# A change to a kernel

A Trainium2 kernel in raw Bass. Each change is traced through the code before it is run; then its result is given, and at the end why.

## The inputs

From the reference program:

~~~python
D_MODEL = 1024
BATCH = 1
SEQ = 512
DEPTH = 2
CHUNK = 64
SB_HEADS = 4
SB_HEAD_DIM = 64
SB_BLOCK = 128
GDN_HEADS = 4
GDN_HEAD_DIM = 128
GDN_CONV = 4
SC_WIDTH = 256
SC_CONV = 3
D_FF = 2816
PLE_DIM = 256
LN_EPS = 1e-5
NORM_EPS = 1e-6
ALPHA = (2 * DEPTH) ** 0.25
BETA = (8 * DEPTH) ** -0.25
SB_WIDTH = SB_HEADS * SB_HEAD_DIM
GDN_WIDTH = GDN_HEADS * GDN_HEAD_DIM
MIX_WIDTH = SB_WIDTH + GDN_WIDTH + SC_WIDTH
OFF_SB = 3 * SB_WIDTH
OFF_GDN_QKV = OFF_SB + 3 * GDN_WIDTH
OFF_GDN_Z = OFF_GDN_QKV + GDN_WIDTH
OFF_GDN_A = OFF_GDN_Z + GDN_HEADS
OFF_GDN_B = OFF_GDN_A + GDN_HEADS
IN_COLS = OFF_GDN_B + 3 * SC_WIDTH
HEAD_DIM = 128
N_MEM_TOK = 256
MEM_HEADS = 4
MEM_W = MEM_HEADS * HEAD_DIM
A_GROUPS = ((128, 1), (512, 4), (2048, 16))
N_A_GROUPS = len(A_GROUPS)
A_HEADS = 8
A_W = A_HEADS * HEAD_DIM
B_Q_HEADS = 8
B_KV_HEADS = 2
B_GROUP = B_Q_HEADS // B_KV_HEADS
B_W = B_Q_HEADS * HEAD_DIM
B_KV_W = B_KV_HEADS * HEAD_DIM
MIX_W = A_W
BRANCH_W = MIX_W + MEM_W
def setup_inputs(seed=0):
    out = dict(first_inputs(seed))
    for name, value in second_inputs(seed + 1).items():
        if name != "x":
            out[name + "_2"] = value
    return out
def setup_inputs(seed=0):
    import zlib
    import numpy as np
    out = dict(_drawn_inputs(seed))
    spreads = {}
    factors = {'gdn_norm_w': 8.0,
     'ple_b_gate': 8.0,
     'norm_g_2': 8.0,
     'mem_norm_g_2': 8.0,
     'mem_qn_g_2': 8.0,
     'mem_kn_g_2': 8.0,
     'qn_a_2': 8.0,
     'kn_a_2': 8.0,
     'qn_b_2': 8.0,
     'kn_b_2': 8.0}
    for name, (base, spread) in spreads.items():
        noise = np.random.default_rng([zlib.crc32(name.encode()), seed]).standard_normal(out[name].shape)
        drawn = base * np.exp(spread * noise) if base else spread * noise
        out[name] = __import__('jax').numpy.asarray(drawn.astype(out[name].dtype))
    for name, factor in factors.items():
        out[name] = (out[name] * factor).astype(out[name].dtype)
    return out
~~~

## The kernel

This version passes the check below. Parts that the changes do not touch are left out, as marked.

~~~python
from collections import namedtuple
from contextlib import ExitStack, contextmanager
import numpy as np
import concourse.bass as bass
from concourse import mybir
P = 128
S = 512
D = 1024
DC = D // P
DEPTH = 2
FF = 2816
FFC = FF // P
# ... lines 13 to 74 left out
    at, u = {}, 0
# ... lines 76 to 85 left out
BASE = unit_bases()
def build(nc, T):
    g = Chip()
    with ExitStack() as ctx:
        at = [(nc.sbuf_base + 31) // 32 * 32]
# ... lines 91 to 97 left out
        g.raw, _ = place("raw", (P, RING, UNIT), F32)
        g.wh, _ = place("w_hi", (P, RING, UNIT), F32R)
        g.wl, _ = place("w_lo", (P, RING, UNIT), F32R)
        g.Y, _ = place("Y", (P, DC, S), F32)
        g.XH, _ = place("x_hi", (P, DC, S), F32R)
        g.XL, _ = place("x_lo", (P, DC, S), F32R)
        g.T, squares = place("T", (P, 7, S), F32)
        g.SQ, _ = place("square_parts", (P, 2, S), F32R, squares)
        g.vec, _ = place("vec", (P, N_VEC), F32)
        g.mat, _ = place("mat", (P, N_MAT, P), F32)
        g.small, _ = place("small", (P, 16, 16), F32)
        g.ones, _ = place("ones_r", (P, P), F32R)
        g.suffix, _ = place("suffix_r", (P, P), F32R)
        arena = at[0]
        g.HH, _ = place("h_hi", (P, FFC, S), F32R)
        g.HL, _ = place("h_lo", (P, FFC, S), F32R)
        assert at[0] <= nc.sbuf_usable_end, (at[0], nc.sbuf_usable_end)
        end = at[0]
        def over(name, shape, dt, kib):
            t, off = place(name, shape, dt, arena + kib * 1024)
            assert off + int(np.prod(shape[1:])) * (2 if dt == BF16 else 4) <= end, name
            return t
        g.CV = over("conv_qkv", (P, 12, S), F32, 0)
        g.PR = over("proj_rest", (P, 16, S), F32, 24)
        g.AB = over("ab", (P, S), F32, 56)
        g.VT = over("sb_v_tok", (P, 4, 256), F32, 58)
        g.ZS = over("sb_z", (P, 2, 1280), F32, 62)
        g.SP = over("sb_softplus", (P, 2, 1280), F32, 72)
        g.SPL = over("sb_softplus_lo", (P, 2, 1280), F32R, 72)
        g.SPH = over("sb_softplus_hi", (P, 1280), F32R, 82)
        g.M = over("delta_m", (P, 4, S), F32, 32)
        g.E = over("delta_e", (P, 4, S), F32, 40)
        g.DD = over("delta_d", (P, 4, 2 * P), F32, 52)
        g.XS = over("delta_x", (P, 2, 2, P), F32, 56)
        g.EA = over("delta_ea", (P, 2, 2 * P), F32, 58)
        g.C = over("delta_c", (P, 2, S), F32, 60)
        g.QKM = over("delta_qk", (P, 4, S), F32, 64)
        g.KD = over("delta_k", (P, 4, S), F32, 72)
        g.EG = over("delta_eg", (P, 4, S), F32, 80)
        g.ST = over("delta_state", (P, 2, S), F32, 32)
        g.SD = over("delta_decayed", (P, S), F32, 60)
        g.VN = over("delta_vnew", (P, S), F32, 36)
        g.TM = over("delta_tmp", (P, S), F32, 38)
        g.PT_ = over("ple_p", (P, 2, S), F32, 0)
        g.PH = over("ple_hi", (P, 2, S), F32R, 4)
        g.PL = over("ple_lo", (P, 2, S), F32R, 8)
        g.PP = over("ple_proj", (P, 2, S), F32, 12)
        g.VV = over("v_tok", (P, 3, 4, S), F32, 0)
        g.QR = over("qk", (P, 2, 6, S), F32, 24)
        g.O = over("o", (P, 12, S), F32, 48)
        g.MASK = over("masks", (P, NT, 768), BF16, 72)
        g.ROPE = over("rope", (P, 2, S), F32, 78)
        g.RS = over("rstd", (P, 2, S), F32, 82)
        g.TR = over("rope_partner", (P, S), F32, 86)
        g.OH = over("o_hi", (P, 12, S), F32R, 0)
        g.OL = over("o_lo", (P, 12, S), F32R, 24)
        g.MEM = over("mem", (P, DC, N_MEM), F32, 60)
        g.NH = tuple(over(f"norm_hi{i}", (P, DC, N_MEM), F32R, k) for i, k in enumerate((68, 24)))
        g.NL = tuple(over(f"norm_lo{i}", (P, DC, N_MEM), F32R, k) for i, k in enumerate((76, 32)))
        g.MH = over("mem_hi", (P, DC, N_MEM), F32R, 56)
        g.ML = over("mem_lo", (P, DC, N_MEM), F32R, 64)
        g.MK = over("mem_k", (P, 4, N_MEM), F32, 48)
        g.MV = over("mem_v", (P, 2, S), F32, 52)
        g.MQ = over("mem_q", (P, 4, S), F32, 56)
        g.G = over("gate", (P, 12, S), F32, 24)
        g.OHM = over("mem_o_hi", (P, 4, S), F32R, 72)
        g.BV = over("b_v", (P, 4, 256), F32, 0)
        g.BK = over("b_k", (P, 2, S), F32, 4)
        g.BQ = over("b_q", (P, 8, S), F32, 8)
        g.ps = ctx.enter_context(nc.psum_tensor("ps", [P, 8, S], F32))
# ... lines 168 to 174 stand in the diff
            ab_t gates_in gates_out g_done gcol_mm gcol_done ug_done gb_mm eg_done kd_in so_done egc_done
            xzero_done ea_done dec_in dec_out kk_mm m_done kt_done kd_done vt_done vb_done c_done xmat_done xcopy_done ymat_done turn_done dcopy_done
            e_done qdec_done ks_done r_done vn_mm vn_done o_mm ogate_done ds_mm s_done osq_done oss_mm osr_done
            value_mm rope_read memhi_done memlo_done qraw_done qsq_done sqhi_done sqlo_done ones_done qss_mm qrs_done qk_done vcopy_done
            s_mm smax_done p_done pn_done pt_mm ptc_done o_mm2 o_done gate_done silu_g_done gout_done ohi_done olo_done proj_copied
            sort_in sort_out rms_done""".split()
        g.s = namedtuple("Semaphores", names)(*(ctx.enter_context(nc.semaphore(n)) for n in names))
        g.x_landed = [ctx.enter_context(nc.semaphore(f"x_landed{j}")) for j in range(DC)]
        g.raw_landed = [ctx.enter_context(nc.semaphore(f"raw_landed{i}")) for i in range(RING)]
        block = ctx.enter_context(nc.Block())
        block.sync(lambda sp: sync_program(nc, sp, g, T))
        block.gpsimd(lambda pool: pool_program(nc, pool, g, T))
        block.scalar(lambda act: act_program(nc, act, g, T))
        block.vector(lambda dve: dve_program(nc, dve, g, T))
        block.tensor(lambda pe: pe_program(nc, pe, g, T))
Unit = namedtuple("Unit", "kind u t r mid")
Sum = namedtuple("Sum", "r width")
Pair = namedtuple("Pair", "r")
Group = namedtuple("Group", "e0 n k")
R_MEM, E_MEM, ARENA_LANDED = (0, 56), (0, 48), (2, 3)
R_A, E_A, R_B, E_B = 8, 16, 64, 64
V_MEM, V_A, V_B = (0, 26), 2, 28
N_TILES_ATT = (48, 96)
LAST_GROUPS = (Group(E_MEM[1], 48, 49), Group(E_MEM[1], 48, 50))
OUT_ORDER = (tuple(range(12)), (8, 9, 10, 11, 0, 1, 2, 3, 4, 5, 6, 7))
AHEAD, AHEAD_GATE = 4, 4
OUT_BANKS = (0, 1, 2, 3, 6, 7, 4, 5)
def ahead_of(op):
    return op.t - AHEAD_GATE if isinstance(op, Unit) and op.kind == "gate" and op.t >= AHEAD_GATE else None
def out_hi(g, i, t):
    return g.OHM[:, t, :] if i and t < AHEAD else g.OH[:, t, :]
def silu_count(i, t):
    return 12 * i + t + 1 - (AHEAD if i else 0)
def memory_rest(i, groups):
    u0, r0 = BASE["AB"][i], R_MEM[i]
    ops = [Pair(r0)] + [Unit("mem_k", u0 + 4 + t, t, r0 + t, None) for t in range(2, 4)] + [Pair(r0 + 2)]
    for t in range(4):
        mid = groups.pop(0) if t >= 2 and groups else None
        ops.append(Unit("mem_q", u0 + 8 + t, t, r0 + 4 + t, mid))
        if t >= 1 and groups:
            ops.append(groups.pop(0))
        ops.append(Sum(r0 + 4 + t, S))
    return ops
def plan_a():
    groups = [Group(0, 16, k) for k in range(18)]
    ops = memory_rest(0, [])
    u = BASE["A"] + U_MEM
    for half in range(2):
        for t in range(12):
            mid = None
            if half and t in (1, 2, 3) and groups:
                mid = groups.pop(0)
            ops.append(Unit("a_v", u, 12 * half + t, None, mid))
            u += 1
            if groups:
                ops.append(groups.pop(0))
        for hd in range(4):
            for t in range(6):
                r = R_A + 24 * half + 6 * hd + t
                ops.append(Unit("a_qk", u, t, r, None))
                u += 1
                if groups and (hd == 0 or t in (1, 2, 4, 5)):
                    ops.append(groups.pop(0))
                ops.append(Sum(r, S))
            if hd == 0:
                groups = [Group(E_A + 16 * half, 16, k) for k in range(18)]
# ... lines 241 to 246 left out
def plan_b():
    groups = [Group(E_MEM[1], 48, k) for k in range(51)]
    ops = memory_rest(1, groups)
    u = BASE["B"] + U_MEM
# ... lines 251 to 282 left out
    at = 1024 + S * (e % 3)
# ... lines 284 to 294 left out
    return r + 1 - sum(f <= r for f in FAST)
def square_cols(r, width):
    return slice(r % 2 * N_MEM, r % 2 * N_MEM + N_MEM) if width == N_MEM else slice(0, width)
def normed(g, r):
    if r in range(R_MEM[0], R_MEM[0] + 8) or r in range(R_MEM[1], R_MEM[1] + 8):
        t = r % 8
        return g.MK[:, t, :] if t < 4 else g.MQ[:, t - 4, :]
    if r < R_MEM[1]:
        return g.QR[:, (r - R_A) // 6 % 2, (r - R_A) % 6, :]
    return g.BK[:, r - R_B, :] if r < R_B + 2 else g.BQ[:, r - R_B - 2, :]
V_SB, V_CONV, V_SC, V_Z = 1, 7, 19, 25
SB_START, SB_STEP = 5, 4
V_VT, V_GATES, V_SBO = 7, 8, 24
V_QKN, V_DECAY, V_TURN = 20, 23, 25
OUT_BANK = (5, 6, 7, 3)
def qk_tiles(v):
    return range(3 * (v - V_QKN), min(3 * (v - V_QKN) + 3, 8)) if V_QKN <= v < V_DECAY else ()
def mix_bank(v):
    return v % 4 if v < SB_START else 3 + (v - SB_START) % 3
def sb_head(v, lag):
    h, rest = divmod(v - SB_START - lag, SB_STEP)
    return h if rest == 0 and 0 <= h < HEADS else None
def sb_out(g, t):
    return g.T[:, (6, 0)[t], :]
SB_OFF = (0, 512, 1024, 896)
SB_LEN = (512, 384, 256, 128)
def mixer_norm(l):
    return 4 * l + 1
def blocks(x, lev, side):
    return x.rearrange("p (q two b) -> p q two b", two=2, b=2 ** lev)[:, :, side, :]
def packed(x, lev):
    return x.rearrange("p (q b) -> p q b", b=2 ** lev)
SUMS = DC - 1
HALF = S // 2
HALVES = (slice(0, HALF), slice(HALF, S))
LAST = DC - 1
def late(n):
    return (6, 7) if n % 2 else (7,)
def early(n):
    return DC - len(late(n))
EARLY_AT = [sum(early(m) for m in range(n)) for n in range(9)]
LATE_AT = [sum(2 * len(late(m)) for m in range(n)) for n in range(9)]
SUM_AT = [sum(8 if m % 2 else 7 for m in range(n)) for n in range(9)]
SQ_AT = [sum(10 if m % 2 else 9 for m in range(n)) for n in range(9)]
Y_TAIL = EARLY_AT[8]
def y_early(n, j):
    return EARLY_AT[n] + j + 1
def y_late(n, half, j):
    return LATE_AT[n] + half * len(late(n)) + late(n).index(j) + 1
def summed(n, j, half=0):
    return SUM_AT[n] + j + 1 + (half if j in late(n) else 0)
def squared(n, j, half=0):
    return SQ_AT[n] + j + 1 + (half * len(late(n)) if j in late(n) else 0)
def stat(n, half, which):
    return 4 * n + 2 * half + which + 1
def by_half(n, half, j):
    return 16 * n + 8 * half + j + 1
def x_split(q, half, j):
    return j + 1 if q == 0 else 8 + 16 * (q - 1) + 8 * half + j + 1
LATE_BANK = {0: {(7, 0): 7, (7, 1): 3}, 1: {(6, 0): 7, (7, 0): 4, (6, 1): 3, (7, 1): 5},
             3: {(6, 0): 2, (7, 0): 3, (6, 1): 4, (7, 1): 5}}
STAT_BANK = {0: (4, 7), 1: (6, 3), 3: (6, 4)}
SLOT_BANK = {0: (5, 6), 1: (4, 7), 3: (7, 3)}
def norm_kind(n):
    return n % 4 if n % 2 else 0
# ... lines 360 to 365 stand in the diff
X_PARTS = (HALVES, (slice(0, S),))
X_EARLY = (0, 4)
SQUARE_SLOTS = ((2, 3, 4, 0, 1), (2, 3, 4))
VALUE_BANK = ((1, 5), (6, 7))
def rms_bank(g, i, part):
    if i == 0:
        return g.ps[:, 2, HALVES[part]], norm_bank(g, 7, part)[1], (norm_slot(g, 7, 0), norm_slot(g, 7, 1))
    return g.ps[:, 2, :], g.ps[:, 3, :], (g.ps[:, 4, :], g.ps[:, 5, :])
def key_out(g, i, t):
    return g.ps[:, 0, t * N_MEM:(t + 1) * N_MEM] if i == 0 else g.ps[:, t, 0:N_MEM]
def rms_square(g, i, part, j):
    return g.T[:, SQUARE_SLOTS[i][j % len(SQUARE_SLOTS[i])], X_PARTS[i][part]]
def rsq(i, part, j):
    return 16 * i + 8 * part + j + 1
def rsum(i, part, j):
    return 16 * i + 8 * part + j + 1 if i == 0 else 16 + j - 2
def gate_unit(u0, j):
    return u0 + j + (0, 0, 0, 1, 1, 2, 2, 2)[j]
PROJ_UNIT = (3, 6)
def sync_program(nc, sp, g, T):
    s = g.s
    w = T["weights"]
    def load(k, u, wait):
        src = w[u, :, :]
        if wait is not None:
            sp.wait_ge(s.lo_ready, wait)
        sp.dma_start(g.raw[:, k, :], src).then_inc(g.raw_landed[k], 16)
    for u in range(RING):
        load(u, u, None)
        for j in range(4 * u, 4 * u + 4) if u < 2 else ():
            sp.dma_start(g.Y[:, j, :], T["x_t"][:, j, :]).then_inc(g.x_landed[j], 16)
    sp.dma_start(g.vec[:, :], T["vecs"]).then_inc(s.const_landed, 16)
    sp.dma_start(g.mat[:, :, :], T["mats"]).then_inc(s.const_landed, 16)
    sp.dma_start(g.MEM[:, :, :], T["mem_t"]).then_inc(s.mem_landed, 16)
    with sp.Fori(1, N_UNITS // RING) as i:
        for k in range(RING):
            src = w[bass.ds(sp.snap(i * RING + k), 1), :, :].rearrange("a p n -> p (a n)")
            sp.wait_ge(s.lo_ready, i * RING + (k - RING + 1))
            sp.dma_start(g.raw[:, k, :], src).then_inc(g.raw_landed[k], 16)
    for u in range(N_UNITS // RING * RING, N_UNITS):
        load(u % RING, u, u - RING + 1)
    for n, j in enumerate(OUT_BANKS):
        sp.wait_ge(s.y_done, Y_TAIL + 8 + n + 1)
        sp.dma_start(T["out"][:, j, :], g.Y[:, j, :]).then_inc(s.out_landed, 16)
    sp.wait_ge(s.out_landed, 16 * DC)
def pool_program(nc, pool, g, T):
    s = g.s
    def low(k, ready):
        pool.wait_ge(s.hi_ready, ready)
        for part in (slice(0, UNIT // 2), slice(UNIT // 2, UNIT)):
            ins = pool.tensor_tensor(g.wl[:, k, part], g.raw[:, k, part], g.wh[:, k, part], ALU.subtract)
        ins.then_inc(s.lo_ready, 1)
    def low_many(u0, u1):
        u = u0
        while u < u1:
            loops = (u1 - u) // RING if u % RING == 0 else 0
            if loops > 1:
                with pool.Fori(u // RING, u // RING + loops) as i:
                    for k in range(RING):
                        low(k, i * RING + (k + 1))
                u += loops * RING
# ... lines 427 to 438 stand in the diff
            pool.wait_ge(s.eg_done, 4 * m + n + 1)
            pool.wait_ge(s.kk_mm, 4 * m + n + 1)
# ... lines 441 to 446 stand in the diff
            at = BASE["AB"][i] + (8, 6)[i]
            square_low(R_MEM[i] + r, N_MEM)
        for op in PLANS[i]:
            if isinstance(op, Unit) and op.r is not None and op.r not in FAST:
                low_many(at, op.u + 4)
                at = op.u + 4
                square_low(op.r, N_MEM if op.kind == "mem_k" else S)
    low_many(at, N_UNITS)
def act_program(nc, act, g, T):
    s, ps, flat = g.s, g.ps, g.flat
    link = Link(act, s.act_link)
    fn = nc.scalar.activation
    eps_ffn, eps_ln, eps_rms, one = (g.small[:, 15, k:k + 1] for k in range(4))
    def vec(name, k, n=1):
        return g.vec[:, VEC[name][0] + k:VEC[name][0] + k + n]
    def log_exp_tables():
        act.preload_act_table_set("natural_log_exp_and_others")
    def hi(u0, i=0):
        k = u0 % RING
        if u0 >= N_UNITS:
            return
        act.wait_ge(g.raw_landed[k], i * 16 + 16 * (u0 // RING + 1))
        if u0 >= RING:
            act.wait_ge(s.unit_done, i * RING + (u0 - RING + 1))
        fn(g.wh[:, k, :], g.raw[:, k, :], ACT.Copy).then_inc(s.hi_ready, 1)
    def hi_many(u0, n):
        loops = n // RING
        if loops > 1:
            with act.Fori(0, loops) as i:
                for k in range(RING):
                    hi(u0 + RING + k, i)
        else:
            loops = 0
        for k in range(loops * RING, n):
            hi(u0 + RING + k)
    def square(n, j, half=None):
        cols = slice(0, S) if half is None else HALVES[half]
        if j >= 2:
            act.wait_ge(s.sqsum_done, summed(n, j - 2))
        if half is None:
            act.wait_ge(s.y_done, y_early(n, j))
        else:
            act.wait_ge(s.ylate_done, y_late(n, half, j))
        fn(g.T[:, 2 + j % 2, cols], g.Y[:, j, cols], ACT.Square).then_inc(s.sq_done, 1)
    def inv_sqrt(out, src, scale, eps, sem):
        link(fn(out, src, ACT.Ln, scale=scale, bias=eps))
        fn(out, out, ACT.Exp, scale=-0.5).then_inc(sem, 1)
    def mean_square(n, half):
        act.wait_ge(s.stat_done, stat(n, half, 1))
        total, _ = norm_bank(g, n, half)
        fn(g.T[:, 0, HALVES[half]], total, ACT.Square, scale=1.0 / D).then_inc(s.mean_sq, 1)
    def deviation(n, half, eps):
        act.wait_ge(s.var_done, 2 * n + half + 1)
        _, rstd = norm_bank(g, n, half)
        log = g.T[:, 5, HALVES[half]]
        link(fn(log, g.T[:, 6, HALVES[half]], ACT.Ln, bias=eps))
        act.wait_ge(s.centre_done, by_half(n, half, 1))
        fn(rstd, log, ACT.Exp, scale=-0.5).then_inc(s.std_done, 1)
    def x_rstd(i, part):
        total, rstd, _ = rms_bank(g, i, part)
        log = g.T[:, 5, X_PARTS[i][part]]
        act.wait_ge(s.rsum_done, rsum(i, part, DC - 1))
        link(fn(log, total, ACT.Ln, scale=1.0 / D, bias=eps_rms))
        fn(rstd, log, ACT.Exp, scale=-0.5).then_inc(s.std_done, 1)
    def norm(n, eps, units, gates=None, middle=None):
        if n == 0:
            act.wait_ge(s.const_landed, 32)
            fn(g.ones[:, :], g.mat[:, M_ONES, :], ACT.Copy).then_inc(s.ones_done, 1)
            fn(g.suffix[:, :], g.mat[:, M_SUFFIX, :], ACT.Copy).then_inc(s.ones_done, 1)
        units = list(units)
        def next_unit():
            if units:
                hi(units.pop(0))
        def late_part(half):
            for j in late(n):
                if gates is not None:
                    gates(j, half)
                if half == 0 and j == late(n)[0] and n % 4 == 3:
                    square(n, 5)
            for j in late(n):
                square(n, j, half)
        late_part(0)
        mean_square(n, 0)
        next_unit()
        deviation(n, 0, eps)
        for half in range(2):
            cols = HALVES[half]
            for j in range(DC):
                z, shift = norm_slot(g, n, j), vec("ln_b", 8 * n + j)
                act.wait_ge(s.norm_done, by_half(n, half, j))
                if n == 7:
                    if j >= 5:
                        act.wait_ge(s.rsum_done, rsum(0, half, j - 5))
                    fn(rms_square(g, 0, half, j), z, ACT.Square, bias=shift).then_inc(s.rsq_done, 1)
                else:
                    fn(g.XH[:, j, cols], z, ACT.Identity, bias=shift).then_inc(s.xhi_done, 1)
                fn(g.Y[:, j, cols], z, ACT.Identity, bias=shift).then_inc(s.x_done, 1)
                if n == 7 and half:
                    if j == 2:
                        x_rstd(0, 0)
                    if j == 3:
                        next_unit()
                if half == 0:
                    if j == 1:
                        next_unit()
                    if j == 3:
                        late_part(1)
                        next_unit()
                    if j == 5:
                        mean_square(n, 1)
                    if j == 6:
                        deviation(n, 1, eps)
                    if j == 7:
                        if n < 7:
                            next_unit()
                        if middle is not None:
                            middle()
        assert not units
    def x_square(j):
        act.wait_ge(s.y_done, Y_TAIL + j + 1)
        if 3 <= j < X_EARLY[1] + 3:
            act.wait_ge(s.xsum_done, j - 2)
        elif j >= 3:
            act.wait_ge(s.rsum_done, rsum(1, 0, j - 3))
        fn(rms_square(g, 1, 0, j), g.Y[:, j, :], ACT.Square).then_inc(s.rsq_done, 1)
    def ffn(c, n):
        u0, v0 = BASE[f"in{c}"], BASE[f"out{c}"]
# ... lines 574 to 600 left out
        if c == 3:
            for j in range(DC):
                act.wait_ge(s.sort_in, j + 1)
                fn(g.Y[:, j, :], g.T[:, 4 + j % 2, :], ACT.Copy).then_inc(s.sort_out, 1)
# ... lines 605 to 626 left out
    def mixer(m):
        u0 = BASE[f"mix{m}"]
# ... lines 629 to 751 left out
        n, v0 = mixer_norm(m), BASE[f"mixout{m}"]
# ... lines 753 to 756 left out
    def ple(l):
        n, u0 = 4 * l + 3, BASE[f"ple{l}"]
# ... lines 759 to 778 left out
        def gate(j, half):
            cols, out = HALVES[half], g.T[:, 4 + j % 2, HALVES[half]]
# ... lines 781 to 813 left out
        fn(rms_of(g, r, width), log, ACT.Exp, scale=-0.5).then_inc(s.qrs_done, 1)
# ... lines 815 to 829 left out
    def group(op):
# ... lines 831 to 841 left out
        if k < n:
            e = e0 + k
            kind, _, _ = att_kind(e)
# ... lines 845 to 852 left out
    def memory_squares():
        for j in range(DC):
            if j >= 2:
                act.wait_ge(s.mem_sum, j - 1)
            fn(g.T[:, 1 + j % 2, 0:N_MEM], g.MEM[:, j, :], ACT.Square).then_inc(s.mem_sq, 1)
    def memory_rstd():
        log_exp_tables()
        act.wait_ge(s.mem_stat, 1)
        inv_sqrt(g.T[:, 3, 0:N_MEM], ps[:, 4, 0:N_MEM], 1.0 / D, eps_rms, s.mem_std)
    def memory_split(i):
        for j in range(DC):
            act.wait_ge(s.mem_rms, 8 * i + j + 1)
# ... lines 865 to 874 left out
    def memory(i):
        u0 = BASE["AB"][i]
        def split(part, after):
            _, _, slots = rms_bank(g, i, part)
            for j in range(DC):
                act.wait_ge(s.rms_done, rsq(i, part, j))
                fn(g.XH[:, j, X_PARTS[i][part]], slots[j % 2], ACT.Copy).then_inc(s.xhi_done, 1)
# ... lines 882 to 923 left out
    def ahead(h):
        if h < AHEAD:
# ... lines 926 to 931 left out
            fn(out, out, ACT.Exp, scale=-1.0).then_inc(s.osig_done, 1)
# ... lines 933 to 943 left out
        after = None
# ... lines 945 to 966 left out
    def tail(i):
        u0 = BASE["AB"][i] + (U_A, U_B)[i] - 12
# ... lines 969 to 986 left out
    for j in range(DC):
        act.wait_ge(g.x_landed[j], 16)
        fn(g.XH[:, j, :], g.Y[:, j, :], ACT.Copy).then_inc(s.xhi_done, 1)
        if j == 4:
            hi(1)
    for k in range(2, RING):
        hi(k)
    act.wait_ge(s.consts_done, 3)
    for l in range(DEPTH):
        ffn(2 * l, 4 * l)
        mixer(l)
        ffn(2 * l + 1, 4 * l + 2)
        ple(l)
    for i in range(2):
        memory(i)
        attend(i)
        tail(i)
def dve_program(nc, dve, g, T):
    s, ps, flat = g.s, g.ps, g.flat
    link = Link(dve, s.dve_link)
    v = nc.vector
    ones, ident, upper = g.mat[:, M_ONES, :], g.mat[:, M_IDENT, :], g.mat[:, M_UPPER, :]
    def vec(name, k, n=1):
        return g.vec[:, VEC[name][0] + k:VEC[name][0] + k + n]
    def heads(x):
        return x.rearrange("p (h q) -> p h q", h=4)
    def over_heads(x):
        return x.unsqueeze(1).broadcast_to([P, 4, P])
    def over_cols(k, n):
        return g.small[:, k, 4 * n:4 * n + 4].unsqueeze(2).broadcast_to([P, 4, P])
    def small4(k):
        return g.small[:, k, :].rearrange("p (n h) -> p n h", h=4)
    def add_up(acc, sq, j, sem, count):
        if j == 0:
            v.tensor_copy(acc, sq).then_inc(sem, 1)
        else:
            v.tensor_tensor(acc, acc, sq, ALU.add).then_inc(sem, 1)
        dve.wait_ge(sem, count)
    def sum_y(n, j, half=None):
        cols = slice(0, S) if half is None else HALVES[half]
        if half is None:
            dve.wait_ge(s.y_done, y_early(n, j))
        else:
            dve.wait_ge(s.ylate_done, y_late(n, half, j))
        add_up(g.T[:, 0, cols], g.Y[:, j, cols], j, s.ysum_done, summed(n, j, half or 0))
    def sum_sq(n, j, half=None):
        cols = slice(0, S) if half is None else HALVES[half]
        dve.wait_ge(s.sq_done, squared(n, j, half or 0))
        add_up(g.T[:, 1, cols], g.T[:, 2 + j % 2, cols], j, s.sqsum_done, summed(n, j, half or 0))
    def x_sum(j):
        dve.wait_ge(s.rsq_done, rsq(1, 0, j))
        add_up(g.T[:, 1, :], rms_square(g, 1, 0, j), j, s.xsum_done, j + 1)
    def norm(n, write, middle=None):
        def late_part(half):
            for j in late(n):
                write(j, half)
            for j in late(n)[:-1]:
                sum_y(n, j, half)
            if half == 0:
                sum_sq(n, early(n) - 1)
            for j in late(n)[:-1]:
                sum_sq(n, j, half)
        def variance(half):
            _, squares = norm_bank(g, n, half)
            var = g.T[:, 6, HALVES[half]]
            dve.wait_ge(s.mean_sq, 2 * n + half + 1)
            link(v.scalar_tensor_tensor(out=var, in0=squares, scalar=1.0 / D, in1=g.T[:, 0, HALVES[half]],
                                        op0=ALU.mult, op1=ALU.subtract))
# ... lines 1055 to 1062 stand in the diff
                    .then_inc(s.centre_done, 1)
        def scaled(half, j):
            _, rstd = norm_bank(g, n, half)
            dve.wait_ge(s.centre_done, by_half(n, half, j))
            if half or j >= 2:
                dve.wait_ge(s.x_done, by_half(n, half, j - 2))
                if n < 7:
                    dve.wait_ge(s.xlo_done, x_split(n + 1, half, j - 2))
            v.scalar_tensor_tensor(out=norm_slot(g, n, j), in0=g.Y[:, j, HALVES[half]], scalar=vec("ln_g", 8 * n + j),
                                   in1=rstd, op0=ALU.mult, op1=ALU.mult).then_inc(s.norm_done, 1)
        def low(half, j):
            if n < 7:
                cols = HALVES[half]
                dve.wait_ge(s.xhi_done, x_split(n + 1, half, j))
                dve.wait_ge(s.x_done, by_half(n, half, j))
                v.scalar_tensor_tensor(out=g.XL[:, j, cols], in0=norm_slot(g, n, j), scalar=vec("ln_b", 8 * n + j),
                                       in1=g.XH[:, j, cols], op0=ALU.add, op1=ALU.subtract).then_inc(s.xlo_done, 1)
        late_part(0)
        variance(0)
        for half in range(2):
            dve.wait_ge(s.std_done, 2 * n + half + 1)
            for j in range(DC):
                scaled(half, j)
                if j >= 1:
                    low(half, j - 1)
                centre(half, j + 2)
                if half == 0 and j == 3:
                    late_part(1)
                if half == 0 and j == 6:
                    variance(1)
                if half and j == 3 and middle is not None:
                    middle()
            low(half, DC - 1)
    def ffn(c, n):
        u0, v0 = BASE[f"in{c}"], BASE[f"out{c}"]
        def pair(i):
            for k in range(2):
                j = bass.ds(i * 2 + k, 1)
                dve.wait_ge(s.silu_done, i * 2 + (FFC * c + k + 1))
                dve.wait_ge(s.unit_done, i * 4 + (u0 + 2 * k + 2))
                if c == 3:
                    v.tensor_tensor(rows_of(g.T[:, 6, :]), rows_of(g.T[:, 4 + k, :]), classes(ps[:, 2 + k, :]),
                                    ALU.mult).then_inc(s.gated_done, 1)
                else:
                    v.tensor_tensor(g.T[:, 6, :], g.T[:, 4 + k, :], ps[:, 2 + k, :], ALU.mult)\
                        .then_inc(s.gated_done, 1)
                dve.wait_ge(s.gated_done, i * 2 + (FFC * c + k + 2))
                v.tensor_copy(g.HH[:, j, :].rearrange("p a n -> p (a n)"), g.T[:, 6, :]).then_inc(s.hhi_done, 1)
                dve.wait_ge(s.hhi_done, i * 2 + (FFC * c + k + 1))
                v.tensor_tensor(g.HL[:, j, :].rearrange("p a n -> p (a n)"), g.T[:, 6, :],
                                g.HH[:, j, :].rearrange("p a n -> p (a n)"), ALU.subtract).then_inc(s.hlo_done, 1)
                dve.wait_ge(s.hlo_done, i * 2 + (FFC * c + k + 1))
        done = 0
        if c == 0:
            done = 6
            pair(0)
            memory_sums()
            pair(1)
            pair(2)
            memory_norm(0)
            pair(3)
            memory_norm(1)
            pair(4)
            pair(5)
            dve.wait_ge(s.mem_stored, 64)
        with dve.Fori(done, FFC // 2) as i:
            pair(i)
        if c == 3:
            for j in range(DC):
                if j >= 2:
                    dve.wait_ge(s.sort_out, j - 1)
                v.tensor_copy(rows_of(g.T[:, 4 + j % 2, :]), classes(g.Y[:, j, :])).then_inc(s.sort_in, 1)
            dve.wait_ge(s.sort_out, DC)
        def write(j, half=None):
            cols = slice(0, S) if half is None else HALVES[half]
            src, ready = (ps[:, j, :], s.y_done) if half is None else \
                (ps[:, LATE_BANK[0][j, half], 0:HALF], s.ylate_done)
            v.scalar_tensor_tensor(out=g.Y[:, j, cols], in0=g.Y[:, j, cols], scalar=2 * ALPHA, in1=src,
                                   op0=ALU.mult, op1=ALU.add).then_inc(ready, 1)
# ... lines 1142 to 1160 left out
    def mixer(m):
        u0 = BASE[f"mix{m}"]
        def convolve(t, src):
# ... lines 1164 to 1166 left out
            for d in (1, 2, 3):
                ins = v.scalar_tensor_tensor(out=g.CV[:, t, d:S], in0=src[:, 0:S - d], scalar=tap(d),
                                             in1=g.CV[:, t, d:S], op0=ALU.mult, op1=ALU.add)
# ... lines 1170 to 1172 left out
        def short_conv(k, src):
# ... lines 1174 to 1184 left out
            for d in (1, 2):
                link(v.scalar_tensor_tensor(out=h[:, d:S], in0=c[:, 0:S - d], scalar=tap(d), in1=h[:, d:S],
                                            op0=ALU.mult, op1=ALU.add))
# ... lines 1188 to 1244 left out
        for w in range(29):
# ... lines 1246 to 1266 left out
            if w == SB_START:
                dve.wait_ge(s.ab_t, m + 1)
                ab = ps[:, 7, 0:32].rearrange("p (n c) -> p n c", c=8)
                v.tensor_tensor(small4(0), ab[:, :, 0:4],
                                vec("dt_bias", 4 * m, 4).unsqueeze(1).broadcast_to([P, 4, 4]), ALU.add)
                v.tensor_copy(small4(1), ab[:, :, 4:8]).then_inc(s.gates_in, 1)
            h = sb_head(w, 0)
            if h is not None:
# ... lines 1275 to 1279 left out
                for c in range(NT):
                    blk = zs[:, SB_OFF[c]:SB_OFF[c] + P]
                    ins = v.tensor_tensor(blk, blk, g.mat[:, M_DIAG, :], ALU.add)
                ins.then_inc(s.zs_done, 1)
            h = sb_head(w, 1)
            if h is not None:
# ... lines 1286 to 1288 left out
                v.scalar_tensor_tensor(out=sp, in0=g.ZS[:, h % 2, :], scalar=0.0, in1=sp, op0=ALU.max, op1=ALU.add)\
# ... lines 1290 to 1295 left out
            if w == V_GATES + 1:
                dve.wait_ge(s.gates_out, m + 1)
                ga, sp, gg, beta = (g.small[:, k, :] for k in (0, 2, 3, 4))
                link(v.scalar_tensor_tensor(out=sp, in0=ga, scalar=0.0, in1=sp, op0=ALU.max, op1=ALU.add))
# ... lines 1300 to 1302 left out
                link(v.tensor_scalar(beta, beta, 1.0, None, ALU.add))
# ... lines 1304 to 1355 left out
        for n in range(NT):
# ... lines 1357 to 1370 left out
            elif n < NT - 1:
# ... lines 1372 to 1376 left out
                v.tensor_tensor(g.ST[:, (n + 1) % 2, :], g.SD[:, :], ps[:, 3, :], ALU.add).then_inc(s.s_done, 1)
# ... lines 1378 to 1383 left out
        n, v0 = mixer_norm(m), BASE[f"mixout{m}"]
        def write(j, half=None):
            cols = slice(0, S) if half is None else HALVES[half]
            src, ready = (ps[:, OUT_BANK[j % 4], :], s.y_done) if half is None else \
                (ps[:, LATE_BANK[1][j, half], 0:HALF], s.ylate_done)
            v.scalar_tensor_tensor(out=g.Y[:, j, cols], in0=g.Y[:, j, cols], scalar=ALPHA, in1=src,
                                   op0=ALU.mult, op1=ALU.add).then_inc(ready, 1)
# ... lines 1391 to 1403 left out
    def ple(l):
# ... lines 1405 to 1408 left out
        def write(j, half=None):
            cols = slice(0, S) if half is None else HALVES[half]
            proj = ps[:, 4 + j % 4, cols] if half is None else g.PP[:, j - 6, cols]
            link(v.tensor_tensor(g.T[:, 6, cols], g.T[:, 4 + j % 2, cols], proj, ALU.mult))
            v.scalar_tensor_tensor(out=g.Y[:, j, cols], in0=g.Y[:, j, cols], scalar=ALPHA, in1=g.T[:, 6, cols],
                                   op0=ALU.mult, op1=ALU.add).then_inc(s.y_done if half is None else s.ylate_done, 1)
# ... lines 1415 to 1436 left out
    def memory_sums():
        for j in range(SUMS):
            dve.wait_ge(s.mem_sq, j + 1)
            add_up(g.T[:, 0, 0:N_MEM], g.T[:, 1 + j % 2, 0:N_MEM], j, s.mem_sum, j + 1)
    def memory_norm(i):
        dve.wait_ge(s.mem_std, 1)
# ... lines 1443 to 1446 left out
        for j in range(DC):
            if 8 * i + j >= 2:
                dve.wait_ge(s.memlo_done, 8 * i + j - 1)
            v.scalar_tensor_tensor(out=g.T[:, 1 + j % 2, 0:N_MEM], in0=g.MEM[:, j, :], scalar=vec("mem_g", 8 * i + j),
                                   in1=g.T[:, 3, 0:N_MEM], op0=ALU.mult, op1=ALU.mult).then_inc(s.mem_rms, 1)
# ... lines 1452 to 1454 left out
    def qk_raw(r, u, out, bank, width=S, at=0):
# ... lines 1456 to 1464 left out
    def qk_rope(r, u):
# ... lines 1466 to 1484 left out
        v.tensor_tensor(x[0:n, :], x[0:n, :], partner, ALU.add).then_inc(s.qraw_done, 1)
# ... lines 1486 to 1518 left out
    def group(op):
# ... lines 1520 to 1524 left out
        if k < n:
            kind, _, c = att_kind(e)
# ... lines 1527 to 1530 left out
            if kind == "a":
                dve.wait_ge(s.pt_mm, e - 1)
                v.tensor_tensor_reduce(buf, flat[:, 4 * S:4 * S + width], g.MASK[:, c, :], -1.0, -2 * MASKED, ALU.add,
# ... lines 1534 to 1536 left out
        if k >= 2:
            kind, _, _ = att_kind(e - 2)
# ... lines 1539 to 1544 left out
    def memory_raw(i):
        dve.wait_ge(s.unit_done, BASE["AB"][i] + 2)
        for t in range(2):
            v.tensor_copy(g.MK[:, t, :], key_out(g, i, t)).then_inc(s.qraw_done, 1)
    def x_norm(i, part):
        cols = X_PARTS[i][part]
        _, rstd, slots = rms_bank(g, i, part)
        def low(j):
            dve.wait_ge(s.xhi_done, X_SPLIT + rsq(i, part, j))
            v.tensor_tensor(g.XL[:, j, cols], slots[j % 2], g.XH[:, j, cols], ALU.subtract).then_inc(s.xlo_done, 1)
        dve.wait_ge(s.std_done, 16 + 2 * i + part + 1)
        if i == 0:
            dve.wait_ge(s.x_done, by_half(7, 1, DC - 1))
        for j in range(DC):
            if j >= 2 or part:
                dve.wait_ge(s.xlo_done, X_SPLIT + rsq(i, part, j - 2))
            v.scalar_tensor_tensor(out=slots[j % 2], in0=g.Y[:, j, cols], scalar=vec("norm_g", 8 * i + j), in1=rstd,
# ... lines 1562 to 1565 left out
    def memory_values(i):
        dve.wait_ge(s.unit_done, BASE["AB"][i] + 6)
        for t in range(2):
            v.tensor_copy(g.MV[:, t, :], ps[:, VALUE_BANK[i][t], :]).then_inc(s.vcopy_done, 1)
    def memory(i):
        if i == 0:
            x_norm(0, 0)
            x_norm(0, 1)
            for t in range(2, 4):
                qk_raw(t, BASE["AB"][0] + 7, g.MK[:, t, :], 0, N_MEM, (t % 2) * N_MEM)
# ... lines 1576 to 1594 left out
    def ahead(h):
# ... lines 1596 to 1600 left out
        if 1 <= h <= AHEAD:
            o = g.O[:, OUT_ORDER[1][h - 1], :]
            dve.wait_ge(s.osig_done, h)
# ... lines 1604 to 1625 left out
        after = None
# ... lines 1627 to 1657 left out
    def tail(i):
        u0 = BASE["AB"][i] + (U_A, U_B)[i] - 12
# ... lines 1660 to 1664 left out
        for half in range(2):
# ... lines 1666 to 1670 left out
            for n in range(4):
# ... lines 1672 to 1676 left out
                v.tensor_tensor(g.Y[:, j, :], g.Y[:, j, :], ps[:, j, :], ALU.add).then_inc(s.y_done, 1)
# ... lines 1678 to 1681 left out
    for j in range(DC):
        dve.wait_ge(s.xhi_done, j + 1)
        v.tensor_tensor(g.XL[:, j, :], g.Y[:, j, :], g.XH[:, j, :], ALU.subtract).then_inc(s.xlo_done, 1)
# ... lines 1685 to 1699 left out
def pe_program(nc, pe, g, T):
    s, ps, flat = g.s, g.ps, g.flat
# ... lines 1702 to 1723 left out
    def split_tiles(q, u0, outs):
        def part(half, tiles, last):
            cols = HALVES[half]
            for kc in range(DC):
                pe.wait_ge(s.xhi_done, x_split(q, half, kc))
# ... lines 1729 to 1733 left out
                pe.wait_ge(s.xlo_done, x_split(q, half, kc))
                for t in tiles:
                    wh, _ = weight(u0 + t)
# ... lines 1737 to 1746 left out
    def first_tiles(q, u0, outs):
# ... lines 1748 to 1750 left out
        for t, out in enumerate(outs):
            wh, wl = weight(u0 + t)
            pe.wait_ge(s.hi_ready, u0 + t + 1)
            for kc in range(DC):
                c = slice(kc * P, (kc + 1) * P)
                pe.wait_ge(s.xhi_done, kc + 1)
                mm(out, wh[:, c], g.XH[:, kc, :], start=kc == 0, stop=False)
                pe.wait_ge(s.xlo_done, kc + 1)
# ... lines 1759 to 1765 left out
        for half in range(halves):
# ... lines 1767 to 1796 left out
    def half_tile(out, u, half, ready):
        wh, wl = weight(u)
        cols = HALVES[half]
# ... lines 1800 to 1807 left out
    def out_tiles(u0, n):
# ... lines 1809 to 1822 left out
        for q in range(3 * FFC, 4 * FFC):
            ins = block(q, ps[:, LATE_BANK[0][7, 0], 0:HALF], HALVES[0])
        ins.then_inc(s.late_mm, 1)
        pe.wait_ge(s.y_done, y_early(n, 3))
        for q in range(3 * FFC, 4 * FFC):
            ins = block(q, ps[:, LATE_BANK[0][7, 1], 0:HALF], HALVES[1])
# ... lines 1829 to 1832 left out
    def stats(n, half):
        cols = HALVES[half]
        total, squares = norm_bank(g, n, half)
# ... lines 1836 to 1838 left out
        mm(total, ones, g.T[:, 0, cols], start=True, stop=False)
# ... lines 1840 to 1842 left out
        mm(total, ones, g.Y[:, LAST, cols], start=False, stop=True).then_inc(s.stat_done, 1)
# ... lines 1844 to 1846 left out
    def rms_stats(i, part, first, end):
        out, _, _ = rms_bank(g, i, part)
        if X_EARLY[i] and first == X_EARLY[i]:
            pe.wait_ge(s.xsum_done, X_EARLY[i])
            mm(out, ones, g.T[:, 1, :], start=True, stop=False).then_inc(s.rsum_done, 1)
        for j in range(first, end):
            pe.wait_ge(s.rsq_done, rsq(i, part, j))
            mm(out, ones, rms_square(g, i, part, j), start=j == 0, stop=j == DC - 1).then_inc(s.rsum_done, 1)
    def memory_stats():
        out = ps[:, 4, 0:N_MEM]
        pe.wait_ge(s.const_landed, 32)
        pe.wait_ge(s.mem_sum, SUMS)
        mm(out, ones, g.T[:, 0, 0:N_MEM], start=True, stop=False)
        pe.wait_ge(s.mem_sq, 8)
        mm(out, ones, g.T[:, 1 + SUMS % 2, 0:N_MEM], start=False, stop=True).then_inc(s.mem_stat, 1)
    def ffn(c, n):
        u0, v0 = BASE[f"in{c}"], BASE[f"out{c}"]
# ... lines 1864 to 1909 left out
    def mixer(m):
        u0 = BASE[f"mix{m}"]
# ... lines 1912 to 2029 left out
        v0 = BASE[f"mixout{m}"]
# ... lines 2031 to 2100 left out
    def ple(l):
        n, u0 = 4 * l + 3, BASE[f"ple{l}"]
# ... lines 2103 to 2200 left out
    def group(op):
# ... lines 2202 to 2217 left out
        if k >= 2:
            e = e0 + k - 2
            kind, hd, _ = att_kind(e)
# ... lines 2221 to 2233 left out
        if k < n:
            e = e0 + k
            kind, hd, _ = att_kind(e)
# ... lines 2237 to 2246 left out
    def memory(i):
        u0 = BASE["AB"][i]
# ... lines 2249 to 2253 left out
        if i == 0:
# ... lines 2255 to 2260 left out
            pe.wait_ge(s.std_done, 17)
# ... lines 2262 to 2267 left out
            pe.wait_ge(s.std_done, 18)
        else:
# ... lines 2270 to 2275 left out
            pe.wait_ge(s.std_done, 19)
# ... lines 2277 to 2299 left out
    def attend(i):
        for op in PLANS[i]:
            if isinstance(op, Unit) and op.kind == "mem_q" and op.t == 0:
                pe.wait_ge(s.xlo_done, X_SPLIT + 8 * (i + 2))
# ... lines 2304 to 2332 left out
    def tail(i):
        u0 = BASE["AB"][i] + (U_A, U_B)[i] - 12
        for half in range(2):
# ... lines 2336 to 2385 left out
def weight_stream(x):
    parts = []
    for l in range(DEPTH):
        for half in range(2):
            w = x["ffn_w_in"][l, half]
            w = w.reshape(D, 2, FFC, P).transpose(0, 2, 1, 3).reshape(D, 2 * FF)
            out = x["ffn_w_out"][l, half]
            by_tile = out[:, D // 2:].reshape(FFC, P, 4, P).transpose(2, 0, 1, 3).reshape(-1, DC, P, P)
            ffn = [weight_tiles(w), weight_out(out)[:FFC // 2],
                   by_tile.transpose(0, 2, 1, 3).reshape(FFC // 2, P, UNIT)]
            if half == 0:
                parts += ffn
                w = x["mix_w_in"][l]
                ab = np.zeros((D, P), w.dtype)
                ab[:, 0:8] = w[:, 2816:2824]
                gate, c, h = (w[:, 2824 + 256 * k:3080 + 256 * k].reshape(D, 2, P) for k in range(3))
# ... lines 2402 to 2416 left out
    for half in range(2):
# ... lines 2418 to 2428 left out
    parts += [weight_tiles(w[:, 1024:1280]), weight_moving(w[:, 1280:1536], 256), weight_tiles(w[:, 0:1024]),
              weight_tiles(w[:, 2048:])[list(OUT_ORDER[1])],
              weight_out(x["w_out_2"][1].reshape(12, P, D)[list(OUT_ORDER[1])].reshape(12 * P, D))]
# ... lines 2432 to 2481 left out
def kernel(**inputs):
# ... lines 2483 to 2500 left out
    T = {k: nc.dram_tensor("in_" + k, a.shape, mybir.dt.from_np(a.dtype), kind="ExternalInput").ap()
         for k, a in arrays.items()}
# ... lines 2503 to 2506 left out
    out = np.empty((S, D), np.float32)
    out[CLASS_ORDER] = r.results[0]["out_t"].transpose(2, 1, 0).reshape(S, D)
    return out.reshape(1, S, D)
~~~

## The check

Each version is built for the chip and then run in the instruction-level simulator with its race detector on. The run must end, and the outputs must be finite and agree with the reference within bounds. A version can fail by a data race, a semaphore race, a deadlock, NaN or inf, wrong values, a read of memory that it has not written, or a refusal by the build. The simulator fills memory that was never written with NaN and refuses most reads of bytes that still belong to an earlier tile.

## Change 1, to the kernel above

~~~diff
--- before.py
+++ after.py
@@ -168,7 +168,7 @@
         g.flat = g.ps[:, :, :].rearrange("p b n -> p (b n)")
         names = """out_done const_landed arena_landed ple_landed mem_landed mem_stored hi_ready lo_ready unit_done consts_done
             silu_done gated_done hhi_done hlo_done y_done ylate_done late_mm ysum_done sq_done sqsum_done stat_done
-            var_done std_done centre_done norm_done x_done xhi_done xlo_done mean_sq osig_done rsq_done rsum_done xsum_done mem_sq mem_sum mem_stat mem_std mem_rms dve_link act_link out_landed
+            var_done std_done mean_out centre_done norm_done x_done xhi_done xlo_done mean_sq osig_done rsq_done rsum_done xsum_done mem_sq mem_sum mem_stat mem_std mem_rms dve_link act_link out_landed
             ph_done pl_done sig_done proj_evac cvs_done z_done
             sbvt_done sbv_copied z_mm zs_done ln_done sp_done sphi_done splo_done suf_done arg_done att_done sbo_done
             mixsrc_done mixhi_done mixlo_done qksq_done ss_done ssr_done qkn_done
@@ -360,6 +360,8 @@
 def norm_bank(g, n, half):
     b = STAT_BANK[norm_kind(n)][half]
     return g.ps[:, b, 0:HALF], g.ps[:, b, HALF:S]
+def norm_unit(n):
+    return BASE[("mix0", "in1", "ple0", "in2", "mix1", "in3", "ple1")[n]] + 1 + n % 2
 def norm_slot(g, n, j):
     return g.ps[:, SLOT_BANK[norm_kind(n)][j % 2], 0:HALF]
 X_SPLIT = 8 + 16 * 7
@@ -427,12 +429,25 @@
             else:
                 low(u % RING, u + 1)
                 u += 1
+    def centre(n, half):
+        pool.wait_ge(s.mean_out, 2 * n + half + 1)
+        for j in range(2, DC):
+            y = g.Y[:, j, HALVES[half]]
+            pool.tensor_tensor(y, y, g.T[:, 0, HALVES[half]], ALU.add).then_inc(s.centre_done, 1)
+    def norm_low(at, n):
+        u = norm_unit(n)
+        low_many(at, u)
+        centre(n, 0)
+        low_many(u, u + 2)
+        centre(n, 1)
+        return u + 2
     def square_low(r, width):
         cols = square_cols(r, width)
         pool.wait_ge(s.sqhi_done, parts(r))
         pool.tensor_tensor(g.SQ[:, 0, cols], g.T[:, 0, cols], g.SQ[:, 1, cols], ALU.subtract).then_inc(s.sqlo_done, 1)
     at = 0
     for m in range(DEPTH):
+        at = norm_low(at, 4 * m)
         for n in range(NT):
             low_many(at, BASE[f"mix{m}"] + V_DECAY + 1 + n + RING + 1)
             at = BASE[f"mix{m}"] + V_DECAY + 1 + n + RING + 1
@@ -441,6 +456,8 @@
             q = g.CV[:, 0:4, n * P:(n + 1) * P]
             pool.tensor_tensor(q, q, g.EG[:, n, :].rearrange("p (h q) -> p h q", h=4), ALU.mult)\
                 .then_inc(s.qdec_done, 1)
+        for n in range(4 * m + 1, min(4 * m + 4, 7)):
+            at = norm_low(at, n)
     for i in range(2):
         for r in range(2):
             low_many(at, BASE["AB"][i] + (8, 6)[i])
@@ -1055,8 +1072,11 @@
             v.tensor_scalar(var, var, 0.0, None, ALU.max).then_inc(s.var_done, 1)
             for j in range(2):
                 centre(half, j)
+            if n < 7:
+                total, _ = norm_bank(g, n, half)
+                v.tensor_scalar(g.T[:, 0, HALVES[half]], total, -1.0 / D, None, ALU.mult).then_inc(s.mean_out, 1)
         def centre(half, j):
-            if j < DC:
+            if j < (2 if n < 7 else DC):
                 total, _ = norm_bank(g, n, half)
                 y = g.Y[:, j, HALVES[half]]
                 v.scalar_tensor_tensor(out=y, in0=total, scalar=-1.0 / D, in1=y, op0=ALU.mult, op1=ALU.add)\
~~~

### Trace

1. Hunks in order.
- Names: adds the semaphore `mean_out`.
- `norm_unit(n)`: gives the weight unit at which Pool pauses, for n = 0..6.
- Pool program: new `centre(n, half)` updates `g.Y[:, 2..7, half]` in place from `g.T[:, 0, half]` and increments `centre_done`. New `norm_low` places it inside the `low` stream, called with 4*m before the mixer loop.
- Pool, after the mixer loop: `norm_low` for n = 1, 2, 3 and later 5, 6.
- DVE `variance`: writes minus the mean to `g.T[:, 0, half]` and increments `mean_out`.
- DVE `centre`: limited to j < 2 for n < 7. Norm 7 keeps j < 8.

2. Operand legality. Pool's inputs are `g.Y` and `g.T`, both `place`d in SBUF, and the output is `g.Y`. The Trainium skill (PSUM page) bars GpSimd from PSUM, and this is presumably why the mean is copied out first. DVE's `tensor_scalar` takes one PSUM input and writes fp32 to SBUF. Shapes are all [128, 256]. Nothing here is illegal.

3. Are the bytes of `g.T[:, 0, half]` written before Pool reads them, and free to overwrite? ACT writes the squared mean there in `mean_square`, and DVE's first `variance` instruction reads it. That instruction is wrapped in `link`, whose body is not printed. DVE then issues centre(half, 0), centre(half, 1) and the overwrite with `.then_inc(s.mean_out, 1)`. PE's read of the old sum in `stats` precedes `stat_done`, for which `mean_square` waits. Pool waits `mean_out >= 2*n + half + 1`: 1 and 2 for n = 0, 13 and 14 for n = 6. Exactly two increments come per norm, both from DVE, so this wait is unambiguous.

4. Is Y complete when Pool centres it? For half 0, tile 7, and in odd norms tile 6 too, comes from `late_part(0)` on DVE, before `variance(0)`. PE reads `g.Y[:, LAST, cols]` before `stat_done`, and ACT's squares feed the same statistic. For half 1, `late_part(1)` runs at j == 3 and `variance(1)` at j == 6, before `mean_out` 2n+2. The inputs close through those chains, as far as they are printed.

5. Could Pool's place in the unit stream deadlock? For n = 0, u = BASE["mix0"] + 1. Pool does lows below u, then half 0, then u and u+1, then half 1. ACT calls `next_unit()` once before `deviation(n, 0, eps)`, and again at j == 1 and j == 3 in half 0. The call at j == 1 follows a wait on `norm_done` for tile 1, which needs only DVE's tiles 0 and 1. The call at j == 3 needs norm_done of tile 3, hence Pool's tile 3, which Pool performs in half 0 without needing u. Two of these his satisfy u and u+1 before half 1. The `units` lists passed by the callers are left out, so the exact start is unseen; the printed spacing shows no cycle.

6. Now the count on `centre_done`. The waits use `by_half(n, half, j)` = 16n + 8half + j + 1. For n = 0 the expected sequence is DVE to 2, Pool 3..8 for half 0 tiles 2..7, DVE 9 and 10 for half 1 tiles 0 and 1, then Pool 11..16. Does something enforce that order between the two engines?

7. First trips of DVE's half 0 loop: j = 0, `scaled` waits 1; j = 1 waits 2; both are DVE's own. j = 2 waits 3: only Pool's tile 2 can supply it, since DVE issues no further increments until `variance(1)`. j = 3, 4, 5, 6 wait for 4, 5, 6, 7, each supplied by Pool's tiles 3 to 6. These are unique.

8. Trip j = 6 continues: after `scaled(0, 6)` (wait 7), `low(0, 5)` and a no-op centre, DVE runs `variance(1)`. Its waits are `mean_sq >= 2` and the link. `mean_sq` comes from ACT's `mean_square(n, 1)`, behind `stat_done` from PE and behind half 0 trips up to j == 5. ACT's `norm_done` waits for those trips depend on Pool's tiles 0..5 of the half at most. In norms 1, 3 and 5 none of these chains contains Pool's increment for half 0 tile 7. There DVE has only observed the count 16n + 7, which is Pool's tile 6.

9. `variance(1)` then issues `centre(1, 0)` and `centre(1, 1)`, each with `.then_inc(s.centre_done, 1)`, and neither waits on Pool. So in those norms Pool's tile 7 increment and these two DVE increments are concurrent. Past 16n, the count can go 7, 8 (DVE), 9 (DVE), 10 (Pool).

10. Next trip, j = 7: `scaled(0, 7)` does `dve.wait_ge(s.centre_done, by_half(n, 0, 7))`, that is, 16n + 8. It is meant for Pool's tile 7, but in those norms DVE's own `centre(1, 0)` increment can meet it. In those norms DVE may then read `g.Y[:, 7, HALVES[0]]` while Pool is still writing it. Both a semaphore race and, behind it, an unordered access to Y[7] follow in those norms. Before the change all eight increments came from DVE, so the wait had a single meaning.

11. Does another wait rescue `scaled(0, 7)`? The others are `x_done >= by_half(n, 0, 5)` and `xlo_done` for tile 5. Both concern tile 5, and neither reaches Pool's tile 7. In those norms the race stays open.

12. Is the later count affected? ACT's `deviation(n, 1, eps)` waits for 10. Pool's half 1 increments follow `mean_out` 2, which follows both DVE increments, so 10 needs all eight of half 0 plus two. It is sound. `scaled(1, j)` waits 9..16; 9 is read only after the j = 7 trip. Pool's tile 7 is not outstanding there: DVE first waits for `std_done`, which ACT increments only after its wait for 10. From 11 on, Pool must have moved in order.

13. How likely is wrong data in practice? Pool's tile 7 is one short instruction after tile 6, while `variance(1)` holds several DVE operations and linked waits. The timed run would probably read the right Y[7], and the values would be right. The detector judges ordering, though, and in norms 1, 3 and 5 nothing orders the increment.

14. Weighing. The build looks legal, no cycle shows, and the arithmetic is the same mean subtraction. The first fault is in norm 1 at half 0, j = 6 to 7: two engines increment `centre_done` without order, and the wait for 24 can be met by either. The forecast is a semaphore race, with the associated data race on Y[7] as the less likely label.

Verdict before the run: it fails with a semaphore race (chance of passing: 6 in 100).

### Result

The version failed with a data race.

~~~text
PsumBankConflict: PSUM bank conflict (core 0): Activation WRITE(ps) and the earlier DVE READ(ps) both use PSUM bank 4, partitions 0-31, and nothing orders them: the earlier instruction is DVE instruction #148 and engine Activation is only synchronized with DVE instructions through #147.
Prior Instruction I-6091 : DVE TensorScalarPtr out=[dt.float32@T_55_set:[[3584, 128], [1, 256]]] in=[dt.float32@ps_set+2048:[[4096, 128], [1, 256]], -0.0009765625] op0=AluOpType.mult reverse0=False op1=AluOpType.bypass reverse1=False apply_transpose=False is_tensor_scalar_addr=False is_scalar_tensor_tensor=False is_tensor_tensor_scan=False negate_second_output=False  update:S[mean_out]++1
Current Instruction I-1544 : ACT Activation wait:S[centre_done]>=2 out=[dt.float32@ps_set+2304:[[4096, 128], [1, 256]]] in=[dt.float32@T_55_set+2560:[[3584, 128], [1, 256]], 0, -0.5, 0] func=ActivationFunctionType.Exp  update:S[std_done]++1
~~~

## Trying a fix

Activation's `Exp` in `deviation` writes `rstd` into columns 256-511 of bank 4 (norm 0, half 0), while DVE #148 reads `total` in the same bank. That read is the change's mean copy, issued after `centre(half, 1)`. ACT waits only for `centre_done` >= 2, which covers DVE through #147. The same gap occurs in every norm below 7 and both halves. ACT must also wait for `mean_out`; moving the copy before the centres would let Pool's increments mix with DVE's.

Steps 8 to 10 found a second fault: in half 1 of norms 1, 3 and 5, DVE's `centre_done` increments are unordered with Pool's eighth, so `scaled(0, 7)` may count the wrong one. DVE must observe `by_half(n, 0, DC - 1)` before `centre(1, 0)`. Keeping the totals avoids renumbering waits that left-out lines may hold.

~~~diff
--- before.py
+++ after.py
@@ -519,4 +519,6 @@
         link(fn(log, g.T[:, 6, HALVES[half]], ACT.Ln, bias=eps))
         act.wait_ge(s.centre_done, by_half(n, half, 1))
+        if n < 7:
+            act.wait_ge(s.mean_out, 2 * n + half + 1)
         fn(rstd, log, ACT.Exp, scale=-0.5).then_inc(s.std_done, 1)
     def x_rstd(i, part):
@@ -1071,4 +1073,6 @@
                                         op0=ALU.mult, op1=ALU.subtract))
             v.tensor_scalar(var, var, 0.0, None, ALU.max).then_inc(s.var_done, 1)
+            if half and n < 7:
+                dve.wait_ge(s.centre_done, by_half(n, 0, DC - 1))
             for j in range(2):
                 centre(half, j)
~~~

`mean_out` has one writer and two increments per norm, so counts 1 to 14 place each mean read before the matching `Exp`. The wait for 16n + 8 leaves only Pool to supply the eighth increment, and Pool's half 0 needs nothing later from DVE, so no new cycle appears. Norm 7 keeps its old path. The remaining risk lies in left-out callers: the unit lists and any `middle` work touching `g.T[:, 0]`. A pass is likely. Chance of passing: 83 in 100.

The patched version passed the check.

The run confirms the patched version under the detector; it was not run on a chip. The patch cures the bank fault: the `mean_out` wait orders the `Exp` after the mean copy. The `variance(1)` wait closes the trace's count race, but no run tested either hunk alone. DVE now waits for Pool's tile 7 before `centre(1, 0)`. A separate semaphore for Pool's tiles should also mend the count race.

## Why change 1 failed

The message says that nothing orders the two accesses, and the rule is in the Trainium skill's PSUM page: ScalarE and VectorE accesses to one bank and quadrant must not overlap, even at different columns. In the original kernel the wait for tile 1's centring covered the last bank read before the `Exp`, and the later `centre(half, j + 2)` reads came behind `std_done`.

A chip would be harmed if they overlap: `PSUM_COLLISION`, with wrong data in the read. By that page, a write that collides only with a read landed intact. Overlap is likely here, since the wait is released just as the new read becomes next on DVE, but it was not run.

The trace in hindsight. The gap is in step 3. What it says of the order holds, but it asked only whether the bytes of `g.T[:, 0, half]` were free. It never asked who else uses the bank that the new `tensor_scalar` reads, and step 2 checked only that operand's legality. Printed `norm_bank` returns `g.ps[:, b, 0:HALF], g.ps[:, b, HALF:S]`, and `deviation` writes the second.

Step 12 called the half 1 wait for 10 "sound". The count is, but it too omits the new read, here in bank 7.

Step 8 gives Pool "tiles 0..5"; Pool starts at tile 2.

The race of steps 8 to 10 is a real second fault in norms 1, 3 and 5. The first run stopped earlier, so no run showed it. Step 14 was therefore false in calling it the first fault: the bank conflict at ACT's first `deviation` comes before it, and the reported data race is on bank 4, not on Y[7].

To carry over. When a change adds an access to a PSUM bank after the instruction whose semaphore releases another engine's access to that bank, and the two share a quadrant, check that this release or another wait orders the two, whatever columns they use.
